# A change to a kernel

A Trainium2 kernel in raw Bass. Each change is traced through the code before it is run; then its result is given, and at the end why.

## The inputs

From the reference program:

~~~python
D_MODEL = 1024
BATCH = 1
SEQ = 1024
DEPTH = 2
N_META = 16
N_A_LAYERS = DEPTH // 2
N_B_LAYERS = DEPTH - N_A_LAYERS
POOL_WINDOWS = (2, 4, 8, 16)
N_POOL_GROUPS = len(POOL_WINDOWS)
POOL_GROUP_DIM = D_MODEL // N_POOL_GROUPS
HEAD_DIM = 64
N_Q_HEADS = D_MODEL // HEAD_DIM
N_KV_HEADS = max(1, N_Q_HEADS // 8)
GROUP = N_Q_HEADS // N_KV_HEADS
ATTN_DIM = N_Q_HEADS * HEAD_DIM
KV_DIM = N_KV_HEADS * HEAD_DIM
WINDOW = 128
BLOCK = 128
N_BUCKETS = 32
MAX_DISTANCE = 128
D_FF = (((8 * D_MODEL + 2) // 3 + 255) // 256) * 256
EPS = 1e-6
PAD_FRONT = (-N_META) % BLOCK
DEPTH_2 = 1
D_MIX = D_MODEL
D_A = D_MIX // 2
D_B = D_MIX - D_A
HEAD_A = 64
G_A = D_A // HEAD_A
HEAD_B = 64
H_B = D_B // HEAD_B
CHUNK = 128
DECAY_RANK = 64
ICLR_RANK = 64
LN_EPS = 1e-5
GN_EPS = 64e-5
ALPHA = (2 * DEPTH_2) ** 0.25
BETA = (8 * DEPTH_2) ** -0.25
N_COLS_A = 3 * D_A
N_COLS_B = 4 * D_B + DECAY_RANK + ICLR_RANK
N_COLS = N_COLS_A + N_COLS_B
_drawn_inputs = setup_inputs
def setup_inputs(seed=0):
    out = dict(first_inputs(seed))
    for name, value in second_inputs(seed + 1).items():
        if name != "x":
            out[name + "_2"] = value
    return out
def setup_inputs(seed=0):
    import zlib
    import numpy as np
    out = dict(_drawn_inputs(seed))
    spreads = {}
    factors = {'b_k': 24.984,
     'b_q': 3.522,
     'sinks': 8.0,
     'ln_v_g_2': 6.254,
     'ln_v_b_2': 28.554,
     'w_up_2': 4.854,
     'k_k_2': 25.876,
     'gn_g_2': 8.0,
     'gn_b_2': 42.921,
     'ln_b_2': 2.858,
     'b_spatial_2': 3.606}
    for name, (base, spread) in spreads.items():
        noise = np.random.default_rng([zlib.crc32(name.encode()), seed]).standard_normal(out[name].shape)
        drawn = base * np.exp(spread * noise) if base else spread * noise
        out[name] = __import__('jax').numpy.asarray(drawn.astype(out[name].dtype))
    for name, factor in factors.items():
        out[name] = (out[name] * factor).astype(out[name].dtype)
    return out
~~~

## The kernel

This version passes the check below. Parts that the changes do not touch are left out, as marked.

~~~python
import concourse.bass as bass
from concourse import mybir
from contextlib import ExitStack, contextmanager
from itertools import count, groupby
f32 = mybir.dt.float32
f32r = mybir.dt.float32r
ALU = mybir.AluOpType
ACT = mybir.ActivationFunctionType
P = 128
D = 1024
KC = D // P
SEQ = 1024
META = 16
# ... lines 14 to 21 left out
HD = 64
# ... lines 23 to 123 left out
class Builder:
# ... lines 125 to 137 left out
        self.Y = self.sb(ctx, "Y", [P, NT + 1, D])
# ... lines 139 to 144 left out
        first = self.first[:, :].rearrange("p (k f) -> p k f", f=P)
        return [first[:, 2 * i:2 * i + 2] for i in range(2)]
    def sb(self, ctx, name, shape, dt=f32, side="left"):
        return ctx.enter_context(self.nc.sbuf_tensor(name, shape, dt, side=side))
    def ps(self, ctx, name, shape, dt=f32):
# ... lines 150 to 174 left out
        self.XH = self.sb(ctx, name + "XH", [P, KC, tokens], f32r, side)
# ... lines 176 to 183 left out
def pool_stage(b, fetch, residual, store, post_gain, pre_gain, bias):
# ... lines 185 to 188 left out
    XS = 6
    with b.stage() as ctx:
# ... lines 191 to 217 left out
        def placed(x, t):
            if t == 0:
                return x.rearrange("p k (i w) -> p k i w", i=2)[:, :, :, 0:META // 2]
            at = P * (t - 1) + (META // 2 if t <= 4 else META)
# ... lines 222 to 230 left out
        with nc.Block() as block:
# ... lines 232 to 313 left out
            def _(dve):
# ... lines 315 to 317 left out
                def low(t):
                    if 0 <= t < N:
                        dve.wait_ge(s["xh"], t + 1)
                        dve.tensor_tensor(placed(b.XL, t), gathered(turned(t), t), placed(b.XH, t).bitcast(f32), ALU.subtract).then_inc(s["xl"], 1)
# ... lines 322 to 363 left out
            def _(pe):
# ... lines 365 to 370 left out
                for k in range(N + 4):
                    if k < N:
# ... lines 373 to 377 left out
                        for f in range(KC):
                            g = f // 2
                            x = xin[0:r, k % XS, f * P:(f + 1) * P]
                            last = pe.matmul(pt[:, f, 0:r], x, bs[0:r, k % 3, g * r:(g + 1) * r], start=True, stop=True, skip_group_check=True)
                            if k:
                                rp = rows(k - 1)
                                c0 = G * rp + g * META
                                last = pe.matmul(pt[:, f, 0:META], xin[0:rp, (k - 1) % XS, f * P:(f + 1) * P], bs[0:rp, (k - 1) % 3, c0:c0 + META],
# ... lines 386 to 392 left out
                    if 0 <= t < N:
# ... lines 394 to 404 left out
                        for f in range(KC):
                            last = pe.transpose(turned(t)[:, f, 0:r], xn[0:r, t % 2, f * P:(f + 1) * P], b.ident[0:r, 0:r])
                        last.then_inc(s["tp"], 1)
                    t = k - 1
                    if 0 <= t < N:
# ... lines 410 to 413 left out
                        for g in range(G):
# ... lines 415 to 417 left out
                            for i in range(2):
# ... lines 419 to 421 left out
                                last = pe.matmul(o, pH[:, t % 2, c, 0:r], wL[:, c], start=False, stop=(i == 1))
                        last.then_inc(s["mx"], 1)
class Tail:
# ... lines 425 to 495 left out
    def scalar_kept(self, act, t, i):
        s, st, half = self.s, self.st, slice(512, D)
# ... lines 498 to 508 left out
        s, st, Y = self.s, self.st, self.b.Y
# ... lines 510 to 565 left out
        s, st, Y = self.s, self.st, self.b.Y
# ... lines 567 to 581 left out
    def vector_low(self, dve, t):
        if 0 <= t < self.N:
            r, o = self.tiles[t][1], self.cols(t)
            for i, f in enumerate(self._halves(t)):
                dve.wait_ge(self.s["xh"], t + i + 1)
                dve.tensor_tensor(self.b.XL[:, f, o], self._turned(t, f), self.b.XH[:, f, o].bitcast(f32), ALU.subtract).then_inc(self.s["xl"], 1)
    def vector_second(self, dve, t):
        s, st, Y, xn = self.s, self.st, self.b.Y, self.xn
# ... lines 590 to 605 left out
    def vector_scaled(self, dve, t):
        s = self.s
        if t >= 2:
            dve.wait_ge(s["xl"], t - 1)
# ... lines 610 to 613 left out
    def half(self, dve, c, t, out):
        pass
    def tensor(self, pe, t):
# ... lines 617 to 619 left out
        if t >= self.slots:
# ... lines 621 to 626 left out
            else:
                pe.wait_ge(s["xl"], t - self.slots + 1)
        for half in self._halves(t):
            for f in range(half.start, half.stop):
                if self.diagonal:
                    last = pe.matmul(self.tp[:, t % self.slots, f, 0:r], src[:, f * P:(f + 1) * P], self.xn[0:r, t % 2, 0:r], start=True, stop=True)
                else:
                    last = pe.transpose(self.tp[:, t % self.slots, f, 0:r], src[:, f * P:(f + 1) * P], self.b.ident[0:r, 0:r])
            last.then_inc(s["tp"], 1)
HALF_Q = NQ // 2
QUARTER = 4 * P
# ... lines 638 to 644 stand in the diff
    HQ = HALF_Q
    wgu = ins["w_gate_up"][layer].rearrange("c p k f -> p c (k f)")
    wdn = ins["w_down"][layer]
# ... lines 648 to 650 left out
    FIRST_TILE = 1 if off else 0
    with b.stage() as ctx:
        ps = b.ps(ctx, name + "ps", [P, 8, 512])
        with ExitStack() as early:
            with ExitStack() as plain:
# ... lines 656 to 667 stand in the diff
        ring = b.sb(ctx, name + "ring", [P, R, 4, 512], f32r)
        KB = b.sb(ctx, name + "kb", [P, HQ, 512])
        strips = b.sb(ctx, name + "strips", [P, 512]) if off else None
        Y = b.Y[:, :, :].rearrange("p t d -> p (t d)")
        rawO = Y[:, 0:8 * QUARTER].rearrange("p (s f) -> p s f", f=QUARTER)
        lowO = b.Y_rounded[:, 0:8 * QUARTER].rearrange("p (s f) -> p s f", f=QUARTER)
        highO = b.Y_rounded[:, 8 * QUARTER:15 * QUARTER].rearrange("p (s f) -> p s f", f=QUARTER)
# ... lines 675 to 681 stand in the diff
            return x[:, 1024 * at:1024 * (at + 1)].rearrange("p (n f) -> p n f", f=512)
        at_z = 1024 * (HQ - in_h)
        z = xl_flat[:, at_z:at_z + 5 * 512].rearrange("p (n f) -> p n f", f=512)
        s = {n: b.sem(ctx, name + n) for n in ("r0", "chi", "clo", "cls", "sv", "sh", "sl", "t", "hi", "lo", "prod", "cp", "c", "g1", "g2", "h", "chain",
                                               "hs", "mt", "first", "zs", "ad", "sum_a", "sum_b", "h2", "l2", "pd", "ev", "acc", "last", "meta", "strips", "msum", "mout")}
        s_md = [b.sem(ctx, f"{name}md{p}") for p in range(2)]
# ... lines 688 to 693 left out
        bank_a, bank_b = ((4, 5, 6, 7), (0, 1, 2, 3)) if off else ((0, 1, 2, 3), (4, 5, 6, 7))
        META_BANK = 6
        tp = ps[:, bank_b[0]:bank_b[0] + 4].rearrange("p (s c) (f t) -> p s (c f) t", s=2, t=P)
        def out_ready(eng, t):
            if t < FIRST_TILE:
                eng.wait_ge(s["mout"], 2)
                return
            i, t = (t - FIRST_TILE) // 4, (t - FIRST_TILE) % 4
# ... lines 702 to 708 stand in the diff
        CLASSICAL = ((0, 2, 1, 0), (2, 1, 0, 2))
        def quarter(x, k, i):
            return x[:, k:k + 4, half * i:half * (i + 1)]
        S1, S3, S4 = range(3)
        def operand(p):
            if p in (0, 2, 5, 6):
# ... lines 715 to 721 stand in the diff
        def src(q, upper, k):
            return wgu[:, bass.ds((NQ if upper else 0) + q, 1), QUARTER * k:QUARTER * (k + 1)].rearrange("p c f -> p (c f)")
        def src_both(q):
            return wgu[:, bass.ds(NQ + q, 1)].rearrange("p c (k f) -> p (c k) f", f=QUARTER)
# ... lines 726 to 732 stand in the diff
        steps = [(p, j) for p in ORDER for j in range(HQ)]
        AHEAD = 3
        def parts(n):
# ... lines 736 to 757 left out
        def sources(n):
            p, j = steps[n]
            r = n % R
            if p in ("P1", "P5"):
                return [(slice(0, 2), cache(j))]
            if p in ("P6", "P4"):
                return [(slice(0, 1), ring_plain[:, r, 0:1]), (slice(1, 2), KB[:, j:j + 1])]
            if p == "P7":
                return [(slice(0, 1), ring_plain[:, r, 0:1]), (slice(1, 2), cache(j)[:, 0:1])]
# ... lines 767 to 786 left out
        TOP = tuple(range(FIRST_TILE, FIRST_TILE + 4))
        AT = P7_FIRST + AHEAD + 1
        act_first = {AT + 3 * i: t for i, t in enumerate(TOP)}
        dve_first = {AT + 1 + 3 * i: t for i, t in enumerate(TOP)}
        act_second = {AT + 2 + 3 * i: t for i, t in enumerate(TOP)}
        dve_second = {AT + 3 + 3 * i: t for i, t in enumerate(TOP)}
        act_scaled = {AT + 3 + 3 * i: t for i, t in enumerate(TOP)}
        turn_at = {AT + 4 + 3 * i: t for i, t in enumerate(TOP)}
        high_at = {AT + 8 + 3 * i: t for i, t in enumerate(TOP)}
        low_at = {AT + 9 + 3 * i: t for i, t in enumerate(TOP)}
        if off:
# ... lines 798 to 803 left out
        with nc.Block() as block:
            @block.sync
            def _(sp):
                def fetch_a(q, par):
                    sp.dma_start(raw[par][:, 0], src(q, False, 0)).then_inc(s_w[par][0], 16)
                def fetch_b(q, par):
                    sp.dma_start(raw[par][:, 3:5], src_both(q)).then_inc(s_w[par][1], 16)
# ... lines 811 to 817 stand in the diff
                def store_even(i, m):
                    sp.wait_ge(s["h"], 2 * i + 5)
                    sp.dma_start(hidden(A11, m + 1), sequence(tm[:, 0, 1])).then_inc(s_st[0][0], 16)
                    sp.wait_ge(s["hs"], 4 * m + 1)
                    sp.dma_start(hidden(SUM3, m + 1), sequence(tm[:, 0, 3])).then_inc(s_st[0][1], 16)
                def store_odd(i, m):
                    sp.wait_ge(s["h"], 2 * i + 5)
                    sp.dma_start(hidden(A12, m + 1), sequence(tm[:, 1, 1])).then_inc(s_st[1][0], 16)
                    sp.wait_ge(s["h"], 2 * i + 6)
                    sp.dma_start(hidden(A22, m + 1), sequence(tm[:, 1, 2])).then_inc(s_st[1][1], 16)
                    sp.wait_ge(s["hs"], 4 * m + 2)
                    sp.dma_start(hidden(SUM1, m + 1), sequence(tm[:, 1, 0])).then_inc(s_ss[0], 16)
                    sp.wait_ge(s["hs"], 4 * m + 3)
                    sp.dma_start(hidden(SUM2, m + 1), sequence(tm[:, 1, 3])).then_inc(s_ss[1], 16)
                def store_last(m):
                    sp.wait_ge(s["hs"], 4 * m + 4)
                    sp.dma_start(hidden(SUM4, m + 1), sequence(tm[:, 1, 1])).then_inc(s_ss[2], 16)
                def body(i, par, m, first=False, more=True):
# ... lines 836 to 838 left out
                    if off and par == 0:
# ... lines 840 to 856 left out
                for k in range(2):
                    sp.dma_start(raw[0][:, 6, 2 * P * k:2 * P * (k + 1)], wgu[:, 0, QUARTER + 2 * P * k:QUARTER + 2 * P * (k + 1)]).then_inc(s_w[0][2] if k else s["r0"], 16)
# ... lines 859 to 907 left out
                sp.dma_start(hidden(A12, PAIRS), sequence(tm[:, 1, 1])).then_inc(s_st[1][0], 16)
                sp.wait_ge(s["h"], 2 * N + 4)
                sp.dma_start(hidden(A22, PAIRS), sequence(tm[:, 1, 2])).then_inc(s_st[1][1], 16)
# ... lines 911 to 913 left out
                sp.dma_start(hidden(SUM1, PAIRS), sequence(tm[:, 1, 0])).then_inc(s_ss[0], 16)
                sp.wait_ge(s["hs"], 4 * PAIRS - 1)
                sp.dma_start(hidden(SUM2, PAIRS), sequence(tm[:, 1, 3])).then_inc(s_ss[1], 16)
# ... lines 917 to 922 left out
                if off:
                    sp.wait_ge(s["meta"], PAIRS + 2)
                for n in range(BEFORE + 3, len(steps)):
                    if n == P1_FIRST:
                        for k, kind in enumerate((A11, A21, A12, A22)):
# ... lines 928 to 946 left out
            @block.gpsimd
            def _(pool):
                if off:
# ... lines 950 to 960 stand in the diff
                                gather(par, i, 4 * m + 2 * par + i + 5, m + 2)
                    for m in range(N // 2):
                        pair(m)
            @block.scalar
            def _(act):
                def high_piece(par, n, made_t):
                    act.wait_ge(s["t"], made_t)
                    act.activation(high[par][:, PIECES_HI[n]], raw[par][:, PIECES_LO[n]], ACT.Copy).then_inc(s["hi"], 1)
                def classical_high():
                    act.wait_ge(b.s_first, fetched)
                    for k in range(2):
                        act.activation(high[0][:, 0, 2 * P * k:2 * P * (k + 1)], b.first[:, 2 * P * k:2 * P * (k + 1)], ACT.Copy).then_inc(s["chi"], 1)
                    for k in range(2):
# ... lines 974 to 977 left out
                        act.activation(high[0][:, 5, 2 * P * k:2 * P * (k + 1)], raw[0][:, 6, 2 * P * k:2 * P * (k + 1)], ACT.Copy).then_inc(s["chi"], 1)
                    act.wait_ge(s_w[0][1], 16)
                    act.activation(high[0][:, 1:4:2], raw[0][:, 3:5], ACT.Copy).then_inc(s["chi"], 1)
                    act.wait_ge(s_w[1][0], 16)
                    act.wait_ge(s_w[1][2], 16)
                    act.activation(high[1][:, 0:6:5], raw[1][:, 0:7:6], ACT.Copy).then_inc(s["chi"], 1)
                    act.wait_ge(s_w[1][1], 16)
                    act.activation(high[1][:, 1:4:2], raw[1][:, 3:5], ACT.Copy).then_inc(s["chi"], 1)
                def classical_silu(q):
                    for i in range(2):
                        act.wait_ge(s["cls"], 4 * q + i + 1)
                        if q:
                            act.wait_ge(s["h"], 2 * (q - 1) + i + 1)
# ... lines 991 to 997 stand in the diff
                    if first != 2:
                        act.wait_ge(s["h"], 2 * i + (4 if first == 1 else 2))
                    else:
                        act.wait_ge(s["sl"], 4)
                    if par == 1 and not first:
                        act.wait_ge(s_ss[0], 16 * m)
                    act.activation(tm[:, par, 0], group(a_group(par)), ACT.Copy).then_inc(s["cp"], 1)
# ... lines 1005 to 1013 left out
                    if off and first != 2:
                        act.wait_ge(s["mt"], 4 * m + (2 if par == 0 and not first else 4))
                    act.activation(tm[:, par, 2], group(C_GROUP), ACT.Copy).then_inc(s["cp"], 1)
# ... lines 1017 to 1026 left out
                    act.activation(tm[:, par, 1], group(a_group(par)), ACT.Copy).then_inc(s["cp"], 1)
# ... lines 1028 to 1034 left out
                    act.activation(tm[:, par, 0], tm[:, par, 0], ACT.Silu).then_inc(s["g1"], 1)
# ... lines 1036 to 1040 left out
                    act.activation(tm[:, par, 3], group(a_group(par)), ACT.Silu).then_inc(s["g2"], 1)
                def half_of(i, par):
                    return (i - par) // 2 if isinstance(i, int) else loop[0]
                def step_high(n):
# ... lines 1045 to 1052 left out
                    for x, a in sources(n):
                        act.activation(ring[:, n % R, 2 + x.start:2 + x.stop], a, ACT.Copy).then_inc(s["h2"], 1)
# ... lines 1055 to 1059 left out
                sum_high(S4, 8)
                for n in range(4):
                    high_piece(0, n, (1, 2, 3, 3)[n])
# ... lines 1063 to 1069 stand in the diff
                    loop[0] = j
                    body(2 * j, 0)
                    body(2 * j + 1, 1)
# ... lines 1073 to 1078 left out
                def copies(first, banks, half_rows, feature):
                    for t in range(4):
                        act.wait_ge(s["pd"], tile_done(first, t))
                        act.activation(b.Y[:, FIRST_TILE + 4 * half_rows + t, 512 * feature:512 * (feature + 1)], ps[:, banks[t]], ACT.Copy).then_inc(s["ev"], 1)
                body(N - 1, 1, more=False)
                done = {P1_FIRST + AHEAD: (P1_FIRST - 1, bank_b, 0, 0), P6_FIRST + AHEAD: (P6_FIRST - 1, bank_b, 1, 1), P3_FIRST + AHEAD: (P3_FIRST - 1, bank_a, 0, 1)}
                for n in range(BEFORE, len(steps)):
                    if n in done:
                        copies(*done[n])
                    if off and n == 7:
                        act.wait_ge(s["meta"], N // 2 + 2)
                        for x in range(4):
                            act.activation(strips[32 * x:32 * x + META], ps[32 * x:32 * x + META, META_BANK], ACT.Copy).then_inc(s["strips"], 1)
                    if off and n == P1_FIRST + 2:
                        for x in range(2):
                            act.wait_ge(s["msum"], x + 3)
                            act.activation(b.Y[0:META, 0, 512 * x:512 * (x + 1)], ps[0:META, bank_a[x]], ACT.Copy).then_inc(s["mout"], 1)
# ... lines 1096 to 1109 left out
                    if n == SPLIT_AT + 1:
# ... lines 1111 to 1114 left out
                        act.activation(b.first_high[:, :], b.first[:, :], ACT.Copy).then_inc(s["first"], 1)
                    step_high(n)
                for k in range(6):
                    if k < 4:
                        act.wait_ge(s["pd"], tile_done(LAST, k))
                        tail.scalar_late(act, LATE[k], ps[:, bank_a[k]], k)
# ... lines 1121 to 1123 left out
                    if off == 0 and k >= 2:
                        tail.scalar_high(act, LATE[k - 2])
                    if off and k >= 2:
                        tail.scalar_high(act, LATE[k - 2])
            @block.vector
            def _(dve):
                def classical_low():
                    for k in range(2):
                        f = slice(2 * P * k, 2 * P * (k + 1))
                        dve.wait_ge(s["chi"], k + 1)
                        dve.tensor_tensor(low[0][:, 0, f], b.first[:, f], high[0][:, 0, f].bitcast(f32), ALU.subtract).then_inc(s["clo"], 1)
                    for k in range(2):
                        f = slice(2 * P * k, 2 * P * (k + 1))
                        dve.wait_ge(s["chi"], k + 3)
                        dve.tensor_tensor(low[0][:, 6, f], raw[0][:, 6, f], high[0][:, 5, f].bitcast(f32), ALU.subtract).then_inc(s["clo"], 1)
                    dve.wait_ge(s["chi"], 5)
                    dve.tensor_tensor(low[0][:, 3:5], raw[0][:, 3:5], high[0][:, 1:4:2].bitcast(f32), ALU.subtract).then_inc(s["clo"], 1)
                def classical_low_next():
                    dve.wait_ge(s["chi"], 6)
                    dve.tensor_tensor(low[1][:, 0:7:6], raw[1][:, 0:7:6], high[1][:, 0:6:5].bitcast(f32), ALU.subtract).then_inc(s["clo"], 1)
                    dve.wait_ge(s["chi"], 7)
                    dve.tensor_tensor(low[1][:, 3:5], raw[1][:, 3:5], high[1][:, 1:4:2].bitcast(f32), ALU.subtract).then_inc(s["clo"], 1)
                def classical_hidden(q):
                    for i in range(2):
                        dve.wait_ge(s["g1"], 2 * q + i + 1)
                        dve.wait_ge(s["cls"], 4 * q + 3 + i)
                        if q:
                            dve.wait_ge(s_st[0][i], 16 * q)
# ... lines 1152 to 1159 stand in the diff
                    dve.wait_ge(s["sv"], at)
                    dve.tensor_tensor(out, x, y, op).then_inc(s["sv"], 1)
# ... lines 1162 to 1168 stand in the diff
                        dve.wait_ge(s["prod"], 7 * (i - 2) + 5)
                    dve.wait_ge(s_w[par][0], a_at)
                    dve.wait_ge(s_w[par][1], b_at)
                    dve.tensor_tensor(x[:, 1:6:4], x[:, 3:5], x[:, 0:4:3], ALU.subtract).then_inc(s["t"], 1)
# ... lines 1173 to 1178 left out
                    dve.tensor_tensor(x[:, 7], x[:, 6], x[:, 2], ALU.subtract).then_inc(s["t"], 1)
                def low_piece(par, i, n):
                    dve.wait_ge(s["t"], 3 * i + 3)
                    dve.wait_ge(s["hi"], 4 * i + n + 1)
                    dve.tensor_tensor(low[par][:, PIECES_LO[n]], raw[par][:, PIECES_LO[n]], high[par][:, PIECES_HI[n]].bitcast(f32), ALU.subtract).then_inc(s["lo"], 1)
                def at(m, par):
                    return (16 * (m + 1) if par == 0 else 16 * (m + 2), 16 * (m + 2), 16 * (m + 2))
                def pair_difference(i, m):
                    dve.wait_ge(s["h"], 2 * i + 6)
                    dve.tensor_tensor(tm[:, 0, 3], tm[:, 0, 1], tm[:, 0, 2], ALU.subtract).then_inc(s["hs"], 1)
                def pair_sums(i, m):
                    dve.wait_ge(s["h"], 2 * i + 8)
                    dve.tensor_tensor(tm[:, 1, 0], tm[:, 0, 2], tm[:, 1, 2], ALU.add).then_inc(s["hs"], 1)
                    dve.wait_ge(s["hs"], 4 * m + 2)
                    dve.tensor_tensor(tm[:, 1, 3], tm[:, 1, 0], tm[:, 0, 1], ALU.subtract).then_inc(s["hs"], 1)
                def pair_last(m):
                    dve.wait_ge(s_st[1][0], 16 * (m + 1))
                    if off:
                        dve.wait_ge(s["mt"], 4 * m + 8)
                    dve.wait_ge(s["hs"], 4 * m + 3)
                    dve.tensor_tensor(tm[:, 1, 1], tm[:, 1, 1], tm[:, 1, 3], ALU.subtract).then_inc(s["hs"], 1)
                def body(i, par, m, wait=True, more=True, pair=True):
# ... lines 1201 to 1203 left out
                    if more:
                        made_sums(o, i + 1, wait, *at(m + par, o))
# ... lines 1206 to 1209 left out
                    dve.tensor_tensor(tm[:, par, 1], tm[:, par, 1], group(C_GROUP), ALU.add).then_inc(s["c"], 1)
# ... lines 1211 to 1217 left out
                    dve.tensor_tensor(tm[:, par, 2], tm[:, par, 2], group(a_group(par)), ALU.add).then_inc(s["c"], 1)
# ... lines 1219 to 1223 left out
                    dve.tensor_tensor(tm[:, par, 0], tm[:, par, 0], group(C_GROUP), ALU.add).then_inc(s["c"], 1)
                    dve.wait_ge(s["g1"], 4 + i + 1)
                    dve.tensor_tensor(tm[:, par, 1], tm[:, par, 1], tm[:, par, 0], ALU.mult).then_inc(s["h"], 1)
# ... lines 1227 to 1229 left out
                    dve.tensor_tensor(tm[:, par, 2], tm[:, par, 2], tm[:, par, 3], ALU.mult).then_inc(s["h"], 1)
# ... lines 1231 to 1253 left out
                    dve.tensor_tensor(quarter(b.XL, 0, 1), s2, quarter(b.XH, 0, 1).bitcast(f32), ALU.subtract).then_inc(s["sl"], 1)
# ... lines 1255 to 1284 left out
                def first_pair():
# ... lines 1286 to 1293 left out
                    dve.tensor_tensor(a12, a12, a22, ALU.subtract).then_inc(s["zs"], 1)
                def add_out(first, banks, half_rows, feature, ev):
                    for t in range(4):
# ... lines 1297 to 1299 left out
                        dve.tensor_tensor(y, y, ps[:, banks[t]], ALU.add).then_inc(s["acc"], 1)
                def run():
                    done = {P5_FIRST + AHEAD: (P5_FIRST - 1, bank_a, 0, 0, 0), P7_FIRST + AHEAD: (P7_FIRST - 1, bank_b, 0, 1, 8), P4_FIRST + AHEAD: (P4_FIRST - 1, bank_a, 1, 1, 4)}
                    for n in range(3, len(steps)):
# ... lines 1304 to 1329 left out
                        if n == SPLIT_AT + 2:
                            dve.wait_ge(s["first"], 2 if first_gain else 1)
                            dve.tensor_tensor(b.first_low[:, :], b.first[:, :], b.first_high[:, :].bitcast(f32), ALU.subtract).then_inc(s["first"], 1)
# ... lines 1333 to 1338 left out
                    for k in range(6):
                        if k < 4:
                            tail.vector_late(dve, LATE[k], ps[:, bank_a[k]], lambda made: made.then_inc(s["last"], 1))
                        if 1 <= k < 5:
                            tail.vector_second(dve, LATE[k - 1])
                        if off == 0 and k >= 2:
                            tail.vector_low(dve, LATE[k - 2])
                        if off == 0 and 1 <= k < 5:
                            tail.vector_scaled(dve, LATE[k - 1])
                        if off and k >= 2:
# ... lines 1349 to 1352 left out
            def _(pe):
                def matmul3(o, wh, wl, xh, xl, first, last):
                    pe.matmul(o, wh, xh, start=first, stop=False, skip_group_check=True)
                    pe.matmul(o, wh, xl, start=False, stop=False, skip_group_check=True)
                    return pe.matmul(o, wl, xh, start=False, stop=last, skip_group_check=True)
                def classical_part(q, upper, i, ks):
# ... lines 1359 to 1374 stand in the diff
                        pe.wait_ge(s["clo"], k // 2 + 1)
                        for i in range(2):
                            classical_part(0, 0, i, (k, k + 1))
# ... lines 1378 to 1381 left out
                def classical_second():
                    pe.wait_ge(s["clo"], 6)
                    pe.wait_ge(s["g1"], 2)
                    classical_part(1, 0, 0, range(KC))
                    pe.wait_ge(s["h"], 1)
# ... lines 1387 to 1393 stand in the diff
                    classical_part(1, 1, 0, range(KC))
                    pe.wait_ge(s["g1"], 3)
# ... lines 1396 to 1412 stand in the diff
                    pe.wait_ge(s["lo"], 4 * i + 1)
                    if first:
                        pe.wait_ge(s["h"], 2 + first)
# ... lines 1416 to 1418 left out
                    if first == 1:
                        pe.wait_ge(s["g1"], 4)
                        pe.wait_ge(s["sl"], 1)
                    else:
                        pe.wait_ge(s["c"], 3 * i)
# ... lines 1424 to 1430 stand in the diff
                    pe.wait_ge(s["cp"], 3 * i + 1)
                    pe.wait_ge(s["lo"], 4 * i + 2)
                    if first == 1:
                        pe.wait_ge(s["sl"], 4)
# ... lines 1435 to 1445 left out
                def tile(n, t, bank, fresh, last):
                    r = n % R
                    f = slice(P * t, P * (t + 1))
                    ah, al = ring[:, r, 2, f], ring[:, r, 0, f]
                    bh, bl = ring[:, r, 3], ring[:, r, 1]
                    o = ps[:, bank]
                    pe.matmul(o, ah, bh, start=fresh, stop=False, skip_group_check=True)
                    pe.matmul(o, ah, bl, start=False, stop=False, skip_group_check=True)
                    return pe.matmul(o, al, bh, start=False, stop=last, skip_group_check=True)
                def emptied(p, t):
                    if p == "P2" and off and t >= 2:
                        pe.wait_ge(s["c"], 3 * N)
                    if p == "P1":
                        pe.wait_ge(s["c"], 3 * N)
                        pe.wait_ge(s["g2"], N)
                        if off:
# ... lines 1462 to 1475 left out
                for n in range(LAST):
                    p, j = steps[n]
                    bank = bank_b if p in ("P2", "P5", "P3") else bank_a
                    fresh = j == 0 and p in ("P2", "P1", "P5")
# ... lines 1480 to 1498 left out
                    if off and n == 7:
                        pe.wait_ge(s["strips"], 4)
                        for y in range(2):
                            if y:
                                pe.wait_ge(s["msum"], 2)
                            for x in range(2):
                                at = slice(32 * x + 64 * y, 32 * x + 64 * y + META)
# ... lines 1506 to 1530 left out
def project_features(b, fetch, name, chunks, small, evac_act, evac_dve=None, raws=3, guests=(), banks=4, within=False, ready_split=False):
# ... lines 1532 to 1544 left out
    with b.stage(within) as ctx:
# ... lines 1546 to 1560 left out
        with b.nc.Block() as block:
# ... lines 1562 to 1654 left out
            def _(pe):
                done = s["dve"] if evac_dve else s["act"]
                for m in range(M):
# ... lines 1658 to 1661 left out
                    for us in ([of[0]] if m == 0 else [[u] for u in of[m]]):
                        for k in range(KC):
# ... lines 1664 to 1668 left out
                            for u in us:
# ... lines 1670 to 1673 left out
                                xh, xl = b.XH[:, k, c0:c0 + w], b.XL[:, k, c0:c0 + w]
                                pe.matmul(o, wh, xh, start=(k == 0), stop=False)
                                pe.matmul(o, wh, xl, start=False, stop=False)
                                last = pe.matmul(o, wl, xh, start=False, stop=(k == KC - 1))
# ... lines 1678 to 1681 left out
def project_tokens(b, fetch, name, weights, parts, small, evac, on_act=False, slots=2, raws=3, make_tail=None, order=None, side=None, ready_split=False):
# ... lines 1683 to 1685 left out
    with b.stage() as ctx:
# ... lines 1687 to 1696 left out
        with b.nc.Block() as block:
# ... lines 1698 to 1798 left out
            def _(pe):
                def product(c, t, k):
# ... lines 1801 to 1804 left out
                    xh, xl = (x[:, k, P * t:P * (t + 1)] for x in (b.XH, b.XL))
# ... lines 1806 to 1810 left out
                    last = pe.matmul(o, xl, wh, start=False, stop=(k == KC - 1))
# ... lines 1812 to 1834 left out
class BiasTable:
    W = 3 * P
# ... lines 1837 to 1871 left out
class BiasGuest(Guest):
# ... lines 1873 to 1876 left out
    def sync(self, sp, m):
        W = BiasTable.W
# ... lines 1879 to 1890 left out
        Y = b.Y[:, :, :].rearrange("p t d -> p (t d)")
# ... lines 1892 to 1944 left out
class KeyValueGuest(Guest):
# ... lines 1946 to 1967 left out
    def tensor(self, pe, m):
# ... lines 1969 to 1971 left out
        if 4 <= m < 7:
            if m > 4:
                pe.wait_ge(self.s["moved"], m - 4)
            for i in range(3):
                t = 3 * (m - 4) + i
                last = pe.transpose(self.tv[:, i], self.VT[:, P * t:P * (t + 1)], self.b.ident[:, :])
# ... lines 1978 to 1982 left out
def attention_stage(b, KT, V, QT, bias_rows, sinks):
# ... lines 1984 to 1986 left out
    with b.stage() as ctx:
# ... lines 1988 to 2001 left out
        with nc.Block() as block:
            @block.tensor
            def _(pe):
                for k in range(LAST):
                    if k < U:
# ... lines 2007 to 2009 left out
                        for e in range(2):
                            last = pe.matmul(qk[:, k % 2, e, 0:2 * P], QT[HD * e:HD * (e + 1), p, P * n:P * (n + 1)],
# ... lines 2012 to 2016 left out
                    if 3 <= k < U + 3:
# ... lines 2018 to 2021 left out
                        for e in range(2):
                            for j in range(2):
                                last = pe.transpose(tp[:, u % 2, 2 * e + j], pr[:, u % 4, e, P * j:P * (j + 1)], b.ident[:, :])
                        last.then_inc(s["tp"], 1)
                    if 4 <= k < U + 4:
# ... lines 2027 to 2031 left out
                        for e in range(2):
                            for j in range(2):
                                last = pe.matmul(op[HD * e:HD * (e + 1), u % 2, 0:P], V[:, n + j, HD * kvh:HD * (kvh + 1)], pT[:, u % 2, 2 * e + j],
# ... lines 2035 to 2068 left out
                        dve.tensor_tensor(b.XL[o], op[:, u % 2, 0:P], b.XH[o].bitcast(f32), ALU.subtract).then_inc(s["xl"], 1)
# ... lines 2070 to 2103 left out
def layer1_mixer(b, residual_out, x1, ada_rows, bias_table):
    ins = b.ins
    with b.stage() as ctx:
        KT = b.sb(ctx, "KT", [P, KVH, P * (NT + 1)])
        V = b.sb(ctx, "V", [P, NT + 1, P])
        QT = b.sb(ctx, "QT", [P, KC, SEQ])
        bias_rows = b.sb(ctx, "bias_rows", [P, HEADS, 2 * P])
        sinks = b.sb(ctx, "sinks_rows", [P, HEADS])
        with b.stage() as c2:
            VT = b.sb(c2, "VT", [P, P * (NT + 1)])
# ... lines 2114 to 2225 left out
def gmlp_stage(b):
    U = b.Y[:, 0:4].rearrange("p a (t f) -> p (a t) f", f=DA)
    V = b.Y[:, 4:8].rearrange("p a (t f) -> p (a t) f", f=DA)
# ... lines 2229 to 2234 left out
class GateGuest(Guest):
# ... lines 2236 to 2241 left out
        self.low = PB[:, 16]
# ... lines 2243 to 2301 left out
    def scalar_step(self, act, m):
# ... lines 2303 to 2338 left out
        if m == NB:
            for h in range(2):
                act.wait_ge(self.units["dve"], 2 * (NB - 1) + h + 1)
                last = self.staged[1][:, 512 * h:512 * (h + 1)]
# ... lines 2343 to 2437 left out
def recurrent_inputs(b, PB, tris, out_a, bonus_out, gate_out):
    ins = b.ins
    with b.stage() as ctx:
        W = SEQ + 1
# ... lines 2442 to 2477 left out
def recurrence_stage(b, PB, kk, ab, lw, tris, later):
# ... lines 2479 to 2483 left out
    with b.stage() as ctx:
# ... lines 2485 to 2529 left out
        def at(e, q):
# ... lines 2531 to 2553 left out
        with nc.Block() as block:
# ... lines 2555 to 2655 left out
            def _(dve):
# ... lines 2657 to 2677 left out
                def half(t, e, n):
# ... lines 2679 to 2948 left out
def recurrent_output(b, PB, bv, later, joined, gates):
    nc, ins = b.nc, b.ins
    y, gated = PB[:, 0:4], PB[:, 12:16]
    with b.stage() as ctx:
# ... lines 2953 to 2966 left out
        def sl(i):
# ... lines 2968 to 3064 left out
class FinalTail:
    STEPS = 1
    ALPHA = 2 ** 0.25
    XS = 3
# ... lines 3069 to 3112 left out
    def half(self, dve, c, t, out):
# ... lines 3114 to 3206 left out
~~~

## The check

Each version is built for the chip and then run in the instruction-level simulator with its race detector on. The run must end, and the outputs must be finite and agree with the reference within bounds. A version can fail by a data race, a semaphore race, a deadlock, NaN or inf, wrong values, a read of memory that it has not written, or a refusal by the build. The simulator fills memory that was never written with NaN and refuses most reads of bytes that still belong to an earlier tile.

## Change 1, to the kernel above

~~~diff
--- before.py
+++ after.py
@@ -638,7 +638,8 @@
 def strassen_ffn(b, fetch, name, layer, off, NS, make_tail, first_gain):
     nc, ins = b.nc, b.ins
     half = 512 + off // 2
-    W = half // NS
+    step = 16 * -(-half // 16)
+    CUTS = ((0, 256, 256), (256, half, 0)) if off else ((0, half, 0),)
     N = NQ - 2
     R = 6
     BEFORE = 6
@@ -656,12 +657,12 @@
                 rawE_plain = b.sb(plain, name + "rawE_plain", [P, 8, QUARTER])
             lowE = b.sb(early, name + "lowE", [P, 8, QUARTER], f32r)
             highE = b.sb(early, name + "highE", [P, 7, QUARTER], f32r)
-            b.sb(early, name + "gap", [P, 512])
+            md_gap = b.sb(early, name + "gap", [P, D // 2])
             with ExitStack() as plain:
-                sx_plain = b.sb(plain, name + "sx_plain", [P, 3, 2, 4, half])
-            sx = b.sb(early, name + "sx", [P, 3, 2, 4, half], f32r)
-            tm = b.sb(early, name + "tm", [P, 2, 4, NS, W])
-            md_odd = b.sb(early, name + "md", [P, D]) if off else None
+                sx_plain = b.sb(plain, name + "sx_plain", [P, 3, 2, 4, step])
+            sx = b.sb(early, name + "sx", [P, 3, 2, 4, step], f32r)
+            tm = b.sb(early, name + "tm", [P, 2, 4, half])
+            md_late = b.sb(early, name + "md", [P, D // 2]) if off else None
             mt = b.sb(early, name + "mt", [P, 2, META]) if off else None
         with ExitStack() as plain:
             ring_plain = b.sb(plain, name + "ring_plain", [P, R, 4, 512])
@@ -675,7 +676,7 @@
         raw, low, high = (rawE_plain[:, :, :], rawO), (lowE[:, :, :], lowO), (highE[:, :, :], highO)
         xh_flat = b.XH_plain[:, :, :].rearrange("p k t -> p (k t)")
         xl_flat = b.XL_plain[:, :, :].rearrange("p k t -> p (k t)")
-        md = (Y[:, 15 * QUARTER:15 * QUARTER + D], md_odd[:, :]) if off else None
+        md = tuple((Y[:, at:at + D // 2], Y[:, at + D // 2:at + D]) for at in (15 * QUARTER,)) + ((md_gap[:, :], md_late[:, :]),) if off else None
         in_h = 8
         def cache(j):
             x, at = (xh_flat, j) if j < in_h else (xl_flat, j - in_h)
@@ -702,7 +703,10 @@
             eng.wait_ge(s["acc"], 4 + 4 * i + t + 1)
         tail = make_tail(ctx, out_ready, tp)
         def group(g):
-            return ps[:, NS * g:NS * (g + 1), 0:W]
+            at = 512 * NS * g + CUTS[0][2]
+            return ps[:, :, :].rearrange("p b w -> p (b w)")[:, at:at + half]
+        def slices(g):
+            return [(a, z, ps[:, NS * g + n, o:o + z - a]) for n, (a, z, o) in enumerate(CUTS)]
         def a_group(par):
             return 2 * par
         C_GROUP = 1
@@ -715,7 +719,7 @@
                 k, i = ((0, 0), None, (0, 1), None, None, (4, 0), (4, 1))[p]
                 return quarter(b.XH, k, i), quarter(b.XL, k, i)
             n = {1: S1, 3: S4, 4: S3}[p]
-            return sx[:, n, 0], sx[:, n, 1]
+            return sx[:, n, 0, :, 0:half], sx[:, n, 1, :, 0:half]
         RAW = (0, 1, 2, 4, 5, 6, 7)
         PIECES_LO = (slice(0, 2), slice(2, 5, 2), slice(5, 7), slice(7, 8))
         PIECES_HI = (slice(0, 2), slice(2, 4), slice(4, 6), slice(6, 7))
@@ -726,7 +730,7 @@
         def hidden(kind, j):
             return h_out[:, kind, bass.ds(j, 1)].rearrange("p c t -> p (c t)")
         def sequence(x):
-            return x.rearrange("p n w -> p (n w)")[:, off // 2:off // 2 + 512]
+            return x[:, off // 2:off // 2 + 512]
         def down(q, f):
             return wdn[P * q:P * (q + 1), 512 * f:512 * (f + 1)]
         ORDER = ("P2", "P1", "P5", "P6", "P3", "P7", "P4")
@@ -811,7 +815,8 @@
                 def fetch_c(q, par):
                     sp.dma_start(raw[par][:, 6], src(q, False, 1)).then_inc(s_w[par][2], 16)
                 def fetch_down(q, par):
-                    sp.dma_start(md[par], wdn[bass.ds(q * P, P), :]).then_inc(s_md[par], 16)
+                    for x in range(2):
+                        sp.dma_start(md[par][x], wdn[bass.ds(q * P, P), 512 * x:512 * (x + 1)]).then_inc(s_md[par], 16)
                 def store_classical(q, i):
                     sp.wait_ge(s["h"], 2 * q + i + 1)
                     sp.dma_start(hidden(((A11, A21), (A12, A22))[q][i], 0), sequence(tm[:, 0, 1 + i])).then_inc(s_st[0][i], 16)
@@ -950,11 +955,11 @@
                     def gather(par, i, h_at, used):
                         pool.wait_ge(s["h"], h_at)
                         pool.wait_ge(s["meta"], used)
-                        pool.tensor_copy(mt[:, par, META // 2 * i:META // 2 * (i + 1)], tm[:, par, 1 + i, 0, 0:META // 2]).then_inc(s["mt"], 1)
+                        pool.tensor_copy(mt[:, par, META // 2 * i:META // 2 * (i + 1)], tm[:, par, 1 + i, 0:META // 2]).then_inc(s["mt"], 1)
                     for q in range(2):
                         for i in range(2):
                             pool.wait_ge(s["h"], 2 * q + i + 1)
-                            pool.tensor_copy(mt[:, q, META // 2 * i:META // 2 * (i + 1)], tm[:, 0, 1 + i, 0, 0:META // 2]).then_inc(s["mt"], 1)
+                            pool.tensor_copy(mt[:, q, META // 2 * i:META // 2 * (i + 1)], tm[:, 0, 1 + i, 0:META // 2]).then_inc(s["mt"], 1)
                     def pair(m):
                         for par in range(2):
                             for i in range(2):
@@ -991,7 +996,7 @@
                         act.activation(tm[:, 0, 3 * i], group(CLASSICAL[q][i]), ACT.Silu).then_inc(s["g1"], 1)
                 def sum_high(n, at):
                     act.wait_ge(s["sv"], at)
-                    act.activation(sx[:, n, 0], sx_plain[:, n, 1], ACT.Copy).then_inc(s["sh"], 1)
+                    act.activation(sx[:, n, 0, :, 0:half], sx_plain[:, n, 1, :, 0:half], ACT.Copy).then_inc(s["sh"], 1)
                 def body(i, par, first=0, more=True):
                     m = half_of(i, par)
                     act.wait_ge(s["prod"], 7 * i + 1)
@@ -1063,7 +1068,7 @@
                     if n == 0:
                         classical_silu(1)
                 act.wait_ge(s["cls"], 8)
-                act.activation(quarter(b.XH, 0, 1), tm[:, 1].rearrange("p a n w -> p a (n w)"), ACT.Copy).then_inc(s["sh"], 1)
+                act.activation(quarter(b.XH, 0, 1), tm[:, 1], ACT.Copy).then_inc(s["sh"], 1)
                 body(0, 0, first=1)
                 body(1, 1, first=2)
                 with act.Fori(1, N // 2 - 1) as j:
@@ -1152,8 +1157,8 @@
                             if off:
                                 dve.wait_ge(s["meta"], 1)
                         dve.tensor_tensor(tm[:, 0, 1 + i], tm[:, 0, 3 * i], group(CLASSICAL[q][2 + i]), ALU.mult).then_inc(s["h"], 1)
-                s2 = tm[:, 1].rearrange("p a n w -> p a (n w)")
-                s1, s3, s4 = (sx_plain[:, n, 1] for n in range(3))
+                s2 = tm[:, 1]
+                s1, s3, s4 = (sx_plain[:, n, 1, :, 0:half] for n in range(3))
                 def whole(out, k, i):
                     dve.tensor_tensor(out, quarter(b.XH, k, i).bitcast(f32), quarter(b.XL, k, i).bitcast(f32), ALU.add).then_inc(s["sv"], 1)
                 def combine(out, x, y, op, at):
@@ -1162,7 +1167,7 @@
                 def sum_low(n):
                     dve.wait_ge(s["sv"], 8)
                     dve.wait_ge(s["sh"], (S1, S3, S4).index(n) + 1)
-                    dve.tensor_tensor(sx[:, n, 1], sx_plain[:, n, 1], sx[:, n, 0].bitcast(f32), ALU.subtract).then_inc(s["sl"], 1)
+                    dve.tensor_tensor(sx[:, n, 1, :, 0:half], sx_plain[:, n, 1, :, 0:half], sx[:, n, 0, :, 0:half].bitcast(f32), ALU.subtract).then_inc(s["sl"], 1)
                 def made_sums(par, i, wait, a_at, b_at, c_at):
                     x = raw[par]
                     if wait:
@@ -1359,16 +1364,15 @@
                     for k in ks:
                         at_raw, at_high = ((0, 0), (6, 5), (3, 1), (4, 3))[2 * upper + k // 4]
                         f = slice(P * (k % 4), P * (k % 4 + 1))
-                        for n in range(NS):
-                            t = slice(half * i + W * n, half * i + W * (n + 1))
-                            o = ps[:, NS * CLASSICAL[q][2 * upper + i] + n, 0:W]
+                        for a, z, o in slices(CLASSICAL[q][2 * upper + i]):
+                            t = slice(half * i + a, half * i + z)
                             mm = matmul3(o, high[q][:, at_high, f], low[q][:, at_raw, f], b.XH[:, k, t], b.XL[:, k, t], k == 0, k == KC - 1)
                     if ks[-1] == KC - 1:
                         mm.then_inc(s["cls"], 1)
                 def meta_down(par, strip, first):
                     for x in range(2):
                         at = 32 * (strip + x)
-                        mm = pe.matmul(ps[at:at + META, META_BANK], mt[:, par], md[strip // 2][:, 512 * x:512 * (x + 1)], start=first, stop=True, skip_group_check=True)
+                        mm = pe.matmul(ps[at:at + META, META_BANK], mt[:, par], md[strip // 2][x], start=first, stop=True, skip_group_check=True)
                     return mm
                 def classical_first():
                     for k in range(0, KC, 2):
@@ -1387,7 +1391,7 @@
                     classical_part(1, 0, 1, range(KC))
                     if off:
                         pe.wait_ge(s["mt"], 2)
-                        pe.wait_ge(s_md[0], 16)
+                        pe.wait_ge(s_md[0], 32)
                         meta_down(0, 0, True).then_inc(s["meta"], 1)
                     pe.wait_ge(s["clo"], 7)
                     pe.wait_ge(s["h"], 2)
@@ -1396,17 +1400,17 @@
                     classical_part(1, 1, 1, range(KC))
                 def meta_pair(m):
                     pe.wait_ge(s["mt"], 4 * m + 8)
-                    pe.wait_ge(s_md[0], 16 * (m + 2))
-                    pe.wait_ge(s_md[1], 16 * (m + 2))
+                    pe.wait_ge(s_md[0], 32 * (m + 2))
+                    pe.wait_ge(s_md[1], 32 * (m + 2))
                     meta_down(0, 0, False)
                     meta_down(1, 2, False).then_inc(s["meta"], 1)
                 def product(p, par, g, fresh):
                     xh, xl = operand(p)
-                    for n in range(NS):
-                        t = slice(W * n, W * (n + 1))
+                    for a, z, o in slices(g):
+                        t = slice(a, z)
                         for k in range(4):
                             f = slice(P * k, P * (k + 1))
-                            last = matmul3(ps[:, NS * g + n, 0:W], high[par][:, p, f], low[par][:, RAW[p], f], xh[:, k, t], xl[:, k, t], fresh and k == 0, k == 3)
+                            last = matmul3(o, high[par][:, p, f], low[par][:, RAW[p], f], xh[:, k, t], xl[:, k, t], fresh and k == 0, k == 3)
                     last.then_inc(s["prod"], 1)
                 def body(i, par, m, first=0):
                     a = a_group(par)
@@ -1424,7 +1428,7 @@
                     product(1, par, C_GROUP, True)
                     if off and first == 1:
                         pe.wait_ge(s["mt"], 4)
-                        pe.wait_ge(s_md[1], 16)
+                        pe.wait_ge(s_md[1], 32)
                         meta_down(1, 2, True).then_inc(s["meta"], 1)
                     elif off and par == 0:
                         meta_pair(m - 1)
~~~

### Trace

1. Hunks in order.
- `W` gives way to `step = 16*ceil(half/16)` and `CUTS`.
- `gap` is kept under the name `md_gap`. `sx` rows widen to `step`, `tm` becomes flat, and `md_odd` [P, D] becomes `md_late` [P, 512].
- `md` becomes pairs of halves; the odd pair is (`md_gap`, `md_late`).
- `group` becomes a flat run over banks, and `slices` is new.
- `operand`, `sequence`, `sum_high`, `s2`, `s1/s3/s4` and `sum_low` are re-indexed.
- `fetch_down` issues two DMAs, and the printed waits on `s_md` double.
- `gather`, `classical_part`, `product` and `meta_down` take the new indexing.

2. PSUM shapes. Taking `off` = 16 and NS = 2, `half` = 520. `CUTS` = (0,256,256),(256,520,0). `slices(0)` gives bank 0 columns 256..511 and bank 1 columns 0..263. `group(0)` starts at 256 and runs 520: 256 words end bank 0 and 264 lie in bank 1. For g = 2 the start is 2304, which is bank 4 column 256, ending at bank 5 column 263. `META_BANK` 6 is untouched. With `off` 0 and NS = 1, the group is 512g..512g+511, as before. Both the reads and the matmuls agree.

3. Do the accumulation flags survive? With `off` = 16 each cut lies in one bank, has at most 264 fp32 columns, and starts with `fresh and k == 0` in `product` and with `k == 0` in `classical_part`. The Trainium skill's PSUM page says that a first matmul clears the whole bank's bits over the quadrants written. Only one cut lives in each bank. Nothing is cleared mid-sum.

4. `sx` rows: `step` = 528, and every printed use cuts 0:520. The high part is written by `sum_high`, the low part by `sum_low`, and `operand` reads the same 0:520. The 8 pad words are never read. `s2 = tm[:, 1]` is [P,4,520], matching `quarter`. `sequence` takes 8..519, which is 512 words. `gather` takes words 0..7, as it did with n = 0. These agree.

5. `s_md` counts. One `fetch_down` now adds 32. The first use waits for 32; `meta_pair(m)` waits for 32(m+2): 64 for m = 0, 352 for m = 9. Each is the full count after m+2 fetches, so both halves have landed. The two DMAs share a semaphore, but each wait takes the full total of all those issued, so mixed completions do not matter.

6. Space. `sx` grows by 3·2·4·8·4 = 768 bytes and `md_late` saves 2048. The total shrinks.

7. Which bytes does `md_gap` own after `early` closes? The sizes per partition are: `rawE_plain` 8·512·4 = 16384, `lowE` 16384, `highE` 7·512·4 = 14336, gap 2048. Offsets from the base are raw 0, low 16384, high 32768, gap 47104..49151, then `sx` at 49152. `early` is popped before `ring` is created, so `ring` [P,6,4,512] starts at that base and is 6·8192 = 49152 bytes. Slot 5 starts at 40960; its plane 3 is 47104..49151. That is exactly `md_gap`. The old gap was dead padding that kept the ring off `sx`; the old `md_odd` lay beyond `tm`, clear of the ring.

8. When is slot 5 plane 3 first written? `step_high(n)` writes `ring[:, n % R, 2 + x.start:2 + x.stop]`, and `tile` reads `ring[:, r, 3]` as `bh` for every step, so step 5 fills plane 3. The scalar loop after `body(N - 1, 1, more=False)` starts at `BEFORE` = 6. Steps 0 to 5 must therefore have been made high earlier on that in-order queue: in the omitted lines before that body, or inside it. The exact line is left out, but the printed loop never covers n = 5.

9. When is `md_gap` last needed? D_FF = 2816 gives 22 blocks, so N = 20. The last pair is m = 9. `meta_pair(9)` waits for `s["mt"]` at 44, which needs the hidden products of body 19. `h` in body 19 needs `g1` and `g2`, which scalar's body 19 produces. It then reads `md[1][0]`, which is `md_gap`, through `meta_down(1, 2, False)`.

10. Does any wait hold the scalar write until that read? The printed scalar wait on the meta count is `act.wait_ge(s["meta"], N // 2 + 2)`, under `n == 7`. That is two steps after slot 5. If `step_high(5)` sits ahead of body 19, such a wait could not even be met there, because `meta_pair(9)` depends on scalar's later `g1`. If it sits inside body 19, nothing printed holds it back until the final meta matmul.

11. The DMA side. `fetch_down` for the last odd row writes `md_gap` and signals only `s_md[1]`. The printed waiter for the last count is tensor's `meta_pair(9)`, after the scalar work. So the activation writing ring slot 5 plane 3 and the DMA writing the same bytes have no printed order between them. The DMA page of the Trainium skill says that only the completion semaphore shows that data has landed, so issue order on sync by itself does not help. Whichever lands last, one of w_down's high part for step 5 or the meta operand is damaged.

12. Is the even pair exposed likewise? `md[0]` is still Y at 15·QUARTER, split in two, the same bytes as before. `md_late` lies after `tm` at 49152 + 50688 + 16640 = 116480; KB (22528 bytes) and `strips` end at 73728. It is clear of both.

13. Weighing. The bank-spanning groups, padded sums and doubled counts close. The new tenant of the gap shares bytes with ring slot 5, which is prefilled while the last meta pair is pending. The detector should report the overlapping unordered accesses; wrong meta rows would be the consequence behind it. The residual doubt is the hidden placement of steps 0 to 5. The forecast is a data race on SBUF.

Verdict before the run: it fails with a data race (chance of passing: 13 in 100).

### Result

The version read memory that it had not written, or went out of bounds.

~~~text
RuntimeError: Attempt to read data for sbuf tensor f0gap (id: 40) accessed memory that's potentially conflicting with
  - f0ring (line 148, 
~~~

## Trying a fix

Step 7 found it: the read of `f0gap` meets `f0ring`, the ring laid over the gap. The plane is slot 3's, 30720..32767, since `lowE` reuses `rawE_plain`'s bytes. The message is cut after line 148. Words 8704..9215 of `Y`, just past `md[0]`, can hold that half without more space.

~~~diff
--- before.py
+++ after.py
@@ -658,5 +658,5 @@
             lowE = b.sb(early, name + "lowE", [P, 8, QUARTER], f32r)
             highE = b.sb(early, name + "highE", [P, 7, QUARTER], f32r)
-            md_gap = b.sb(early, name + "gap", [P, D // 2])
+            b.sb(early, name + "gap", [P, D // 2])
             with ExitStack() as plain:
                 sx_plain = b.sb(plain, name + "sx_plain", [P, 3, 2, 4, step])
@@ -677,5 +677,6 @@
         xh_flat = b.XH_plain[:, :, :].rearrange("p k t -> p (k t)")
         xl_flat = b.XL_plain[:, :, :].rearrange("p k t -> p (k t)")
-        md = tuple((Y[:, at:at + D // 2], Y[:, at + D // 2:at + D]) for at in (15 * QUARTER,)) + ((md_gap[:, :], md_late[:, :]),) if off else None
+        at_md = 15 * QUARTER
+        md = ((Y[:, at_md:at_md + D // 2], Y[:, at_md + D // 2:at_md + D]), (Y[:, at_md + D:at_md + D + D // 2], md_late[:, :])) if off else None
         in_h = 8
         def cache(j):
~~~

`rawO`, `highO` and `md[0]` end at word 8704, and 9 rows of 1024 end at 9216, so 512 words fit exactly. The printed `copies` reach that part of `Y` only after a `pd` count that tensor raises behind the last meta pair. No allocation grows. The doubled counts still match two DMAs. The risk is a left-out line that uses the tail of `Y`, or a second fault hidden behind the first. Chance of passing: 82 in 100.

The patched version passed the check.

The run confirms that the odd row's first half can live in the last 512 words of `Y`. The patched version was not run on a chip. The patch cures the fault, adds no wait and keeps the smaller allocation, the split fetches and the doubled counts. That `pd` is raised "behind the last meta pair" rests on left-out lines, and so does the rest of the code leaving those words alone.

## Why change 1 failed

The deciding rule is the stated check's refusal to read bytes that another tensor has since taken. Program order on scalar does not hold back the fill of a ring slot until tensor's last read; only a wait would, and none is printed for that pair.

Before the change the gap was dead padding that nothing read, and the whole odd row lay in `md_odd`, 99328 to 103423 from the base, beyond `strips`, which ends at 73728. That the last `meta_pair` is the reader is likely, since the message names tensors and no instruction. The writer is taken to be scalar's `step_high(3)`, whose call is among the left-out lines; slot 3's next fill, at `n` = 9, comes behind the printed wait on `meta` at `n == 7`. A chip would be harmed (not run): the matmul would multiply by ring data once that write had landed.

The trace in hindsight. Steps 7 to 11 found the real pair of tensors, but step 13 chose the wrong class. Step 10 found no printed wait that keeps scalar's ring write behind the meta read. If the write comes first, the read meets another tensor's bytes, which the stated check refuses. Step 13 assumed that the race detector would speak first and never weighed that rule against it.

Step 7 also counted `rawE_plain` and `lowE` as separate, although `with ExitStack() as plain:` closes between them. Its statement that the old gap kept the ring off `sx` holds for slots 0 to 3 alone: `sx` starts at 32768, and slots 4 and 5, at 32768 to 49151, lie over it. Steps 8, 10, 11 and 13 inherit the wrong slot; the printed wait at `n == 7` comes four steps after the ring's step 3. In step 12 `md_late` starts at 100096, not 116480; its conclusion still holds. The PSUM, `s_md` and `step` checks in steps 2 to 5 were right, and the patched version passes with all of them in place.

To carry over. When a padding tensor in a scope that closes early starts to hold data, lay out the tensor allocated after that scope in bytes, counting closed alias pairs once. If its first write can precede the last read of the padding, weigh the stale-read check as well as the race detector.
